# A change to a kernel

A Trainium2 kernel in raw Bass. Each change is traced through the code before it is run; then its result is given, and at the end why.

## The inputs

From the reference program:

~~~python
D_MODEL = 1024
BATCH = 1
SEQ = 512
DEPTH = 2
N_MIXERS = 2
N_NSA_LAYERS = (DEPTH + N_MIXERS - 1) // N_MIXERS
N_SSD_LAYERS = DEPTH // N_MIXERS
NSA_HEADS = 16
NSA_HEAD_DIM = 64
NSA_KV_GROUPS = 4
NSA_HEADS_PER_GROUP = NSA_HEADS // NSA_KV_GROUPS
COMP_BLOCK = 32
COMP_STRIDE = 16
COMP_HIDDEN = 256
SEL_BLOCK = 64
N_SELECT = 16
N_LOCAL_BLOCKS = 2
WINDOW = 512
N_BRANCHES = 3
WIN_Q_BLOCK = 128
SEL_Q_BLOCK = 16
NSA_Q_DIM = NSA_HEADS * NSA_HEAD_DIM
NSA_KV_DIM = NSA_KV_GROUPS * NSA_HEAD_DIM
NSA_PROJ_DIM = NSA_Q_DIM + 2 * N_BRANCHES * NSA_KV_DIM + NSA_HEADS * N_BRANCHES
SSD_EXPAND = 2
SSD_D_INNER = SSD_EXPAND * D_MODEL
SSD_HEAD_DIM = 64
SSD_HEADS = SSD_D_INNER // SSD_HEAD_DIM
SSD_GROUPS = 4
SSD_STATE = 128
SSD_CONV = 4
SSD_CHUNK = 128
SSD_CONV_DIM = SSD_D_INNER + 2 * SSD_GROUPS * SSD_STATE
SSD_PROJ_DIM = SSD_D_INNER + SSD_CONV_DIM + SSD_HEADS
FFN_HIDDEN = 2816
FFN_CONV = 3
RMS_EPS = 1e-6
NEG_INF = -1e30
SEL_FORCE = 1e9
DEPTH_2 = 1
CHUNK = 64
def setup_inputs(seed=0):
    out = dict(first_inputs(seed))
    for name, value in second_inputs(seed + 1).items():
        if name != "x":
            out[name + "_2"] = value
    return out
def setup_inputs(seed=0):
    import zlib
    import numpy as np
    out = dict(_drawn_inputs(seed))
    spreads = {}
    factors = {'ssd_conv_b': 3.601, 'ssd_d': 3.685, 'ada_b_2': 3.679, 'norm_gains_2': 8.0}
    for name, (base, spread) in spreads.items():
        noise = np.random.default_rng([zlib.crc32(name.encode()), seed]).standard_normal(out[name].shape)
        drawn = base * np.exp(spread * noise) if base else spread * noise
        out[name] = __import__('jax').numpy.asarray(drawn.astype(out[name].dtype))
    for name, factor in factors.items():
        out[name] = (out[name] * factor).astype(out[name].dtype)
    return out
~~~

## The kernel

This version passes the check below. Parts that the changes do not touch are left out, as marked.

~~~python
from contextlib import ExitStack
import numpy as np
import concourse.bass as bass
from concourse import mybir
F32 = mybir.dt.float32
F32R = mybir.dt.float32r
ALU = mybir.AluOpType
ACT = mybir.ActivationFunctionType
AX = mybir.AxisListType
P = 128
S = 512
NT = S // P
# ... lines 13 to 15 left out
KF = FH // P
# ... lines 17 to 20 left out
SH = 32
CH = 24
DT_AT = CH
NZ = 16
EPS = 1e-6
NEG = -1e30
QSCALE = HD ** -0.5
ADA_SLICE = 768
# ... lines 29 to 35 stand in the diff
SLOTS = 4
RAWS = 3
# ... lines 38 to 40 left out
PHASES = [
    ("NSA_IN", 21, WHOLE, LEAD), ("NSA_OUT", 8, WHOLE, LEAD), ("UP1", 44, WHOLE, LEAD), ("DOWN1", 8, THIRDS, 1),
    ("SSD_IN", 41, WHOLE, LEAD), ("SSD_OUT", 8, HALVES, 2), ("UP2", 44, WHOLE, LEAD), ("DOWN2", 8, THIRDS, 1),
    ("CONV_IN", 24, WHOLE, LEAD), ("CONV_OUT", 8, WHOLE, LEAD), ("UP3", 44, WHOLE, LEAD), ("DOWN3", 8, THIRDS, 1),
]
START, TILES, PARTS, FIRST = {}, {}, {}, {}
PANELS = []
# ... lines 48 to 63 left out
def panel(name, t, p=0):
    lead, parts = FIRST[name], len(PARTS[name])
    return START[name] + (p * lead + t if t < lead else t * parts + p)
# ... lines 67 to 78 left out
EV, MV = {}, {}
_n = 0
for _name, _k in [("NSA_IN", 17), ("UP1", 44), ("SSD_IN", 41), ("UP2", 44), ("CONV_IN", 24), ("UP3", 44)]:
    EV[_name] = _n
# ... lines 83 to 85 left out
    MV[_name] = _n
    _n += 8
(Q_NSA_PRE, Q_NSA_POST, Q_F1_PRE, Q_F1_POST, Q_SSD_PRE, Q_SSD_POST, Q_F2_PRE, Q_F2_POST,
 Q_CONV_PRE, Q_CONV_POST, Q_F3_PRE, Q_F3_POST) = range(12)
# ... lines 90 to 111 left out
USERS, TURN_AT, PACK_AT, SCORE_AT = [], {}, {}, {}
# ... lines 113 to 133 left out
def taken(c):
# ... lines 135 to 137 left out
class Chain:
# ... lines 139 to 144 left out
    def wait(self, value=None):
        self.eng.wait_ge(self.sem, self.n + self.off if value is None else value)
def build(nc, w8, w22, xT, params, heads, w_cmp, w_ada, out):
    with ExitStack() as ctx:
# ... lines 149 to 166 left out
        rstd_b = sb("rstd_b", [P, S])
        ssum = sb("ssum", [P, S])
        sqr = sb("sqr", [P, 2, S])
# ... lines 170 to 182 left out
        xhi = sb("xhi", [P, KD, S], F32R, at(0))
        xlo = sb("xlo", [P, KD, S], F32R, at(16))
        m_x = sb("m_x", [P, KD, S], F32, at(0))
        hid_hi = sb("hid_hi", [P, KF, S], F32R, at(32))
        hid_lo = sb("hid_lo", [P, KF, S], F32R, at(76))
        UP = 516
        upad = sb("upad", [P, 2, UP], F32, at(120))
        sg = sb("sg", [P, S], F32, at(124.125))
        hid = sb("hid", [P, S], F32, at(126.125))
        qb = sb("qb", [P, 8, S], F32, at(32))
        o_hi = sb("o_hi", [P, KD, S], F32R, at(32))
        o_lo = sb("o_lo", [P, KD, S], F32R, at(48))
# ... lines 195 to 223 left out
        yhi = sb("yhi", [P, NZ, S], F32R, at(48))
        ylo = sb("ylo", [P, NZ, S], F32R, at(16))
# ... lines 226 to 240 left out
        dw = sb("dw", [SH, 5, S], F32, at(102))
        cc = sb("cc", [P, KD, S], F32, at(32))
        cy = sb("cy", [P, KD, S], F32, at(48))
        yc_hi = sb("yc_hi", [P, KD, S], F32R, at(64))
        yc_lo = sb("yc_lo", [P, KD, S], F32R, at(80))
        m_conv = sb("m_conv", [P, KD, S], F32, at(96))
        cpad = sb("cpad", [P, UP], F32, at(112))
        cyt = sb("cyt", [P, 2, S], F32, at(115))
        bank = [ctx.enter_context(nc.psum_tensor(f"bank{k}", [P, 512], F32)) for k in range(8)]
# ... lines 250 to 256 left out
        s_lo = sem("weight_lo_made")
        s_pe = sem("panels_multiplied")
        s_ev = sem("in_tiles_taken")
        s_m = sem("out_tiles_taken")
# ... lines 261 to 271 left out
        s_last = sem("last_squares_made")
# ... lines 273 to 280 left out
        s_sg = sem("gates_silu")
        s_hid = sem("hidden_made")
# ... lines 283 to 295 left out
        s_sc = sem("scores_masked")
# ... lines 297 to 330 left out
        s_ein = sem("segments_made")
        s_ee = sem("segment_exps")
        s_xe = sem("spread_exps")
# ... lines 334 to 340 left out
        s_gb = sem("group_rstd_spread")
# ... lines 342 to 358 left out
        def out_done(eng, s):
            if s % 4 == 3:
                eng.wait_ge(s_xt, XT["NSA_OUT"] + s // 4 + 1)
            else:
                eng.wait_ge(s_ol, 3 * (s // 4) + s % 4 + 1)
        def turn_bank_free(eng, n):
            if n >= 2 and USERS[n - 2] == "turn":
                eng.wait_ge(s_tk, turns_to(n - 1))
            elif n >= 2:
                eng.wait_ge(s_csm, USERS[:n - 1].count("score"))
        def gates_of(t):
            at_ = 24 * (t // 4) + 3 * (t % 4)
# ... lines 371 to 376 stand in the diff
            def load(g):
                src, at_, off, nb = PANELS[g]
# ... lines 379 to 381 left out
                panel_of = w8[at_] if src == "w8" else w22[at_][:, off * P:(off + nb) * P]
                sp.dma_start(raw[g % RAWS][:, 0:nb * P], panel_of).then_inc(s_raw[g % RAWS], 16)
# ... lines 384 to 403 left out
        def _(pool):
# ... lines 405 to 426 left out
            def ada(half):
# ... lines 428 to 448 left out
            pool.wait_ge(s_pe, START["SSD_IN"] + 41)
# ... lines 450 to 458 left out
            for c in range(NT):
                tok = slice(c * P, (c + 1) * P)
                for g in range(4):
                    for u in (2 * g, 2 * g + 1) if c else ():
                        pool.wait_ge(s_xe, 8 * (c - 1) + u + 1)
# ... lines 464 to 478 left out
        def _(pe):
# ... lines 480 to 484 left out
            def stats_a(q):
                if q in ON_PE:
                    if q:
                        pe.wait_ge(s_ms, q)
                    for j in range(KD):
                        pe.wait_ge(s_sa, SQ_AT[q] + j + 1)
                        token_sums(sqr[:, j % 2, :], j == 0, j == KD - 1)                            .then_inc(s_pq if j < KD - 1 else s_stat, 1)
                    return
                if q in LAST:
                    pe.wait_ge(s_last, LAST[q])
                    token_sums(sqr[:, 0, :], False, True).then_inc(s_stat, 1)
                    return
                pe.wait_ge(s_sq, SUMMED[q])
                if q:
                    pe.wait_ge(s_ms, q)
                token_sums(ssum, True, True).then_inc(s_stat, 1)
# ... lines 501 to 506 left out
            def spread_ada(s):
                pe.wait_ge(s_ada_k, KD * (s + 1))
                if s:
                    pe.wait_ge(s_mod, s)
                for f in range(ADA_SLICE // P):
                    mm = pe.matmul(bank[6][:, 6 * s + f:6 * s + f + 1], ada_acc[:, s % 2, f * P:(f + 1) * P],
                                   ones[:, 0:1], start=True, stop=True)
                mm.then_inc(s_adap, 1)
            def product(bk, g, kb, k, last, hi, lo):
                w = g % SLOTS
                cols = slice(kb * P, (kb + 1) * P)
                pe.matmul(bk, whi[w][:, cols], hi[:, k, :], start=k == 0, stop=False)
                pe.matmul(bk, whi[w][:, cols], lo[:, k, :], start=False, stop=False)
# ... lines 520 to 534 stand in the diff
                            continue
                        pe.wait_ge(s_xt, XT[name] + off + kb + 1)
                        for t in range(lead):
                            if kb == 0:
                                pe.wait_ge(s_lo, panel(name, t, p) + 1)
                                if p == 0:
                                    bank_free(t)
                            mm = block_of(t, p, kb)
                            if kb == nb - 1:
# ... lines 544 to 556 stand in the diff
                                pe.wait_ge(s_sq, SUMMED[post])
# ... lines 558 to 563 stand in the diff
            pe.wait_ge(s_const, 1)
            for kb in range(KD):
                pe.wait_ge(s_xt, XT["NSA_IN"] + kb + 1)
                for c in range(3):
                    if kb == 0:
                        pe.wait_ge(s_lo, c + 1)
                    mm = product(psum_ap(c), c, kb, kb, kb == KD - 1, xhi, xlo)
                    if kb == KD - 1:
# ... lines 572 to 595 left out
            def compress_in(kv):
# ... lines 597 to 599 left out
                pe.wait_ge(s_ev, kv + 1)
# ... lines 601 to 609 left out
            pe.wait_ge(s_ev, taken(2))
            whole(GATES, 2)
            compress_in(1)
            pe.wait_ge(s_ev, taken(3))
# ... lines 614 to 621 left out
            pe.wait_ge(s_ev, taken(GATES))
# ... lines 623 to 634 left out
            pe.wait_ge(s_ev, taken(K_FIRST))
            whole(Q_FIRST, 3)
            whole(Q_FIRST + 1, 7)
            def scores(s):
                (t, qt), j = step_of(s), s // 16
                n = (qt + 1) * P
                if s % 4 == 0:
                    pe.wait_ge(s_ev, taken(Q_PANEL[t]))
                for r in range(2):
                    for a in range(2):
                        rows, g = slice(a * HD, (a + 1) * HD), 2 * r + a
                        if s:
                            pe.wait_ge(s_sc, 4 * (s - 1) + g + 1)
                        pe.matmul(bank[g][:, 0:n], qb[rows, t, qt * P:(qt + 1) * P], kb_[rows, r, j, 0:n],
                                  start=True, stop=True).then_inc(s_S, 1)
            def compressed_scores(t):
                pe.wait_ge(s_ev, taken(Q_PANEL[t]))
# ... lines 652 to 659 left out
            def turn(s, unit):
                qt, n = step_of(s)[1], TURN_AT[s] + unit
                turn_bank_free(pe, n)
                for k, g in enumerate(turned_units(s)[unit]):
                    pe.wait_ge(s_P, 4 * s + g + 1)
                    for kb in range(qt + 1):
                        at_ = (k * (qt + 1) + kb) * P
# ... lines 667 to 694 left out
            def filler(i):
                for c, kb in FILLER.get(i, ()):
                    if kb == 0:
                        pe.wait_ge(s_lo, c + 1)
                        pe.wait_ge(s_ev, taken(c - 1))
# ... lines 700 to 707 stand in the diff
                    pe.wait_ge(s_gelu, 4)
                    compressed_scores(0)
                if i + 2 < STEPS:
                    scores(i + 2)
                units = turned_units(i) if 0 <= i < STEPS else []
# ... lines 713 to 715 left out
                if i >= STEPS - 1:
                    for kb in range(3):
                        out_ahead(3 * (i - STEPS + 1) + kb)
# ... lines 719 to 721 left out
                    turn_compressed(i // 4)
                if i >= 0 and after_step(i) is not None:
# ... lines 724 to 737 stand in the diff
                for r in range(2):
                    mm = pe.transpose(bank[5][:, (2 * t + r) * SH:(2 * t + r + 1) * SH],
                                      dtt[:, r, t * P:(t + 1) * P], ident[0:SH, 0:SH])
# ... lines 741 to 743 left out
            pe.wait_ge(s_ev, EV["UP2"])
# ... lines 745 to 750 left out
            def turn_x(c, k):
                if c and k < 2:
                    pe.wait_ge(s_ein, 8 * c - 1 + k)
                    if c > 1:
                        pe.wait_ge(s_xe, 8 * (c - 1) - 1 + k)
# ... lines 756 to 767 left out
            def spread(G):
# ... lines 769 to 774 left out
                for v in range(2):
# ... lines 776 to 778 left out
                    if U >= 2:
                        pe.wait_ge(s_ein, U - 1)
                    if c and U - 8 >= 2:
                        pe.wait_ge(s_xe, U - 8 - 1)
# ... lines 783 to 849 left out
                    group_sums(G - 2)
            group_sums(4 * NT - 2)
            group_sums(4 * NT - 1)
            pe.wait_ge(s_gn, 2)
            pe.wait_ge(s_yk, 4 * NT)
            for g in range(4):
                for t in range(NT):
                    mm = pe.matmul(bank[2 + g if g < 3 else 6][:, t * P:(t + 1) * P],
# ... lines 858 to 881 stand in the diff
        def _(act):
            chain = Chain(act, s_act)
            def weight_hi(g):
                if g >= TOTAL:
                    return
                n = PANELS[g][3] * P
                act.wait_ge(s_raw[g % RAWS], 16 * (g // RAWS + 1))
                if g >= SLOTS:
                    act.wait_ge(s_pe, g - SLOTS + 1)
                act.activation(whi[g % SLOTS][:, 0:n], raw[g % RAWS][:, 0:n], ACT.Copy).then_inc(s_hi, 1)
# ... lines 892 to 894 left out
            def stats_keep(q):
                act.wait_ge(s_bc, q + 1)
                act.activation(rstd_b[:, :], bc_ps[:, :], ACT.Copy).then_inc(s_rb, 1)
            def square(src, j, used, used_at):
                if j >= 2:
                    act.wait_ge(used, used_at + j - 1)
                act.activation(sqr[:, j % 2, :], src, ACT.Square).then_inc(s_sa, 1)
            def project_out(name, m, q):
                n, parts = TILES[name], PARTS[name]
                chain(act.activation(small[:, 12:13], par[:, 0:1], ACT.Square))
                chain.wait()
                chain(act.activation(small[:, 13:14], small[:, 12:13], ACT.Sqrt))
                def panel_done(t, p):
# ... lines 908 to 920 stand in the diff
            def operands(name, gain, updated, squared, added):
                for j in range(KD):
                    if updated is not None:
                        act.wait_ge(s_h, updated + j + 1)
                    act.activation(xhi[:, j, :], h[:, j, :], ACT.Copy, scale=gain(j)).then_inc(s_xh, 1)
                weight_hi(START[name] + SLOTS - 1)
                for j in range(KD):
                    square(h[:, j, :], j, s_pa, added)
            def ffn_up(name, layer, hidden_before, q):
                st, ev = START[name], EV[name]
                def first_tap(c):
                    k = layer * 44 + c
                    act.wait_ge(s_ev, ev + c + 1)
                    act.activation(tmp[:, c % 2, :], upad[:, c % 2, 2:2 + S], ACT.Identity,
                                   scale=col("ffn_w", 3 * k + 2), bias=col("ffn_b", k)).then_inc(s_tap, 1)
                def post(c):
                    t = c // 2
                    if c % 2 == 0:
                        act.wait_ge(s_cg, layer * KF + t + 1)
                        act.activation(sg[:, :], tmp[:, 0, :], ACT.Silu).then_inc(s_sg, 1)
# ... lines 941 to 952 stand in the diff
            for j in range(KD):
                act.dma_start(h[:, j, :], xT[:, j, :]).then_inc(s_x[j], 16)
            act.wait_ge(s_gain, 16)
            for g in range(3):
                weight_hi(g)
                for j in ((0,), (1, 2), (3, 4, 5, 6, 7))[g]:
                    act.wait_ge(s_x[j], 16)
                    act.activation(xhi[:, j, :], h[:, j, :], ACT.Copy, scale=col("gains", j)).then_inc(s_xh, 1)
# ... lines 961 to 967 left out
            act.activation(csil[:, 0:1], csil[:, 0:1], ACT.Copy).then_inc(s_csil, 1)
# ... lines 969 to 975 left out
            for kv, dup in enumerate((dk, dv)):
                act.wait_ge(s_ev, taken(2 * kv + 1))
# ... lines 978 to 997 left out
            act.wait_ge(s_ev, taken(GATES))
# ... lines 999 to 1012 left out
            def keep_turned(s):
# ... lines 1014 to 1016 left out
                for u, gs in enumerate(turned_units(s)):
                    at_ = TURN_AT[s] + u
                    act.wait_ge(s_T, turns_to(at_ + 1))
# ... lines 1020 to 1022 left out
                if s % 4 == 0:
                    t, at_ = s // 4, PACK_AT[s // 4]
                    act.wait_ge(s_T, turns_to(at_ + 1))
                    if t >= 2:
                        act.wait_ge(s_pv, 4 * (t - 1))
                    act.activation(ptc[:, t % 2, :, :].rearrange("p a q -> p (a q)"), turn_bank(at_)[:, 0:2 * P],
                                   ACT.Copy).then_inc(s_tk, 1)
# ... lines 1030 to 1051 left out
            st = START["SSD_IN"]
            def ssd_tap(c):
                act.wait_ge(s_ev, EV["SSD_IN"] + c + 1)
# ... lines 1055 to 1058 left out
            def ssd_silu(c):
                if c > DT_AT:
                    act.wait_ge(s_ev, EV["SSD_IN"] + c + 1)
# ... lines 1062 to 1065 left out
                act.activation(dst, cacc[:, c % 2, :], ACT.Silu).then_inc(s_cv, 1)
            def softplus(part):
                if part == 0:
                    act.wait_ge(s_dt, 1)
                    act.activation(dw[:, 1, :], dw[:, 0, :], ACT.Abs).then_inc(s_dta, 1)
                    act.wait_ge(s_dta, 1)
                    act.activation(dw[:, 1, :], dw[:, 1, :], ACT.Exp, scale=-1.0).then_inc(s_dta, 1)
                    act.activation(hpar[:, 2:3], hpar[:, 1:2], ACT.Exp).then_inc(s_dta, 1)
# ... lines 1074 to 1085 stand in the diff
                elif c == DT_AT:
                    ssd_silu(c - 1)
# ... lines 1088 to 1092 left out
            def group_square(G):
# ... lines 1094 to 1097 left out
                act.activation(tmp[:, 1, :].rearrange("p (r l) -> p r l", r=4),
                               zb[:, 4 * g:4 * g + 4, c * P:(c + 1) * P], ACT.Square).then_inc(s_gq, 1)
            for G in range(4 * NT):
# ... lines 1101 to 1104 left out
                act.activation(cbuf[:, G % 2, :], bank[6][:, 0:P], ACT.Copy).then_inc(s_cbk, 1)
                for v in range(2):
                    U = 2 * G + v
                    act.wait_ge(s_ein, U + 1)
                    if c:
                        if U - 8 >= 4:
                            act.wait_ge(s_y, U - 3)
                        act.activation(xbuf[:, U % 4, :], bank[v][:, :], ACT.Exp).then_inc(s_xe, 1)
# ... lines 1113 to 1125 left out
            for j in range(NZ):
                act.wait_ge(s_hid, KF + j + 1)
                act.activation(yhi[:, j, :], zb[:, j, :], ACT.Copy).then_inc(s_xh, 1)
# ... lines 1129 to 1143 left out
            st = START["CONV_IN"]
            for c in range(24):
                weight_hi(st + c + SLOTS)
                if c >= 16:
                    act.wait_ge(s_hid, 2 * KF + NZ + KD + c - 16 + 1)
                    act.activation(yc_hi[:, c - 16, :], cyt[:, c % 2, :], ACT.Copy).then_inc(s_xh, 1)
            project_out("CONV_OUT", m_conv, Q_CONV_POST)
            modulated("UP3", Q_F3_PRE, 32, 3, 2 * KF + NZ + 2 * KD)
            base_t = 2 * KF + NZ + 3 * KD
            for c in range(44):
                if c % 2 == 0:
# ... lines 1155 to 1161 stand in the diff
                    act.wait_ge(s_hid, base_t + c // 2 + 1)
                    act.activation(hid_hi[:, c // 2, :], hid[:, :], ACT.Copy).then_inc(s_xh, 1)
            project_out("DOWN3", m_x, Q_F3_POST)
# ... lines 1165 to 1169 left out
        def _(dve):
            chain = Chain(dve, s_dve)
            def weight_lo(g):
                if g >= TOTAL:
                    return
                n = PANELS[g][3] * P
                dve.wait_ge(s_hi, g + 1)
                dve.tensor_tensor(wlo[g % SLOTS][:, 0:n], raw[g % RAWS][:, 0:n],
                                  whi[g % SLOTS][:, 0:n].bitcast(F32), ALU.subtract).then_inc(s_lo, 1)
# ... lines 1179 to 1195 left out
            def square_sums(squared, added):
                for j in range(1, KD):
# ... lines 1198 to 1201 left out
                    dve.tensor_tensor(ssum[:, :], first, sqr[:, j % 2, :], ALU.add).then_inc(s_pa, 1)
# ... lines 1203 to 1217 left out
            def keep_modulation(s):
                dve.wait_ge(s_adap, s + 1)
                dve.tensor_copy(mod[:, 6 * s:6 * s + 6], bank[6][:, 6 * s:6 * s + 6]).then_inc(s_mod, 1)
                if s % ADA_HALF < ADA_HALF - 1:
                    return
                f = s // ADA_HALF
                half = mod[:, 24 * f:24 * f + 24]
                dve.wait_ge(s_mod, s + 1)
                chain(dve.tensor_tensor(half, half, par[:, COL["ada_b"] + 24 * f:COL["ada_b"] + 24 * f + 24], ALU.add))
                chain.wait()
                g2 = par[:, COL["gains2"]:COL["gains2"] + 32].rearrange("p (a k) -> p a k", a=4)
                md = mod[:, :].rearrange("p (a k) -> p a k", a=6)
                chain(dve.tensor_scalar(gmod[:, 2 * f, :], md[:, 3 * f + 1, :], 1.0, None, ALU.add))
                chain(dve.tensor_tensor(gmod[:, 2 * f + 1, :], md[:, 3 * f + 2, :], g2[:, 2 * f + 1, :], ALU.mult))
                chain.wait()
                chain(dve.tensor_tensor(gmod[:, 2 * f, :], gmod[:, 2 * f, :], g2[:, 2 * f, :], ALU.mult))
                chain.wait()
            def project_out(name, m, q, ada=None):
                n, parts, mv = TILES[name], PARTS[name], MV[name]
                def panel_done(t, p):
                    g = panel(name, t, p)
                    if t == n - 1 and p == len(parts) - 1:
                        stats(q, D)
# ... lines 1241 to 1248 stand in the diff
                    mt = m[:, t, :]
                    if t == 0:
# ... lines 1251 to 1262 left out
            def ffn_up(name, layer, xt_at, tile_at, q):
                st, ev = START[name], EV[name]
                def lo_of(c):
                    t = c // 2
                    dve.wait_ge(s_xh, xt_at + t + 1)
                    dve.tensor_tensor(hid_lo[:, t, :], hid[:, :], hid_hi[:, t, :].bitcast(F32), ALU.subtract)\
# ... lines 1269 to 1275 stand in the diff
                    k = layer * 44 + c
                    dve.wait_ge(s_tap, layer * (44 + CH) + c + 1)
                    chain(dve.scalar_tensor_tensor(out=tmp[:, v, :], in0=upad[:, v, 1:1 + S],
# ... lines 1279 to 1281 left out
                    ins = dve.scalar_tensor_tensor(out=tmp[:, v, :], in0=upad[:, v, 0:S],
# ... lines 1283 to 1288 left out
                    else:
                        chain(ins)
# ... lines 1291 to 1307 stand in the diff
            for g in range(3):
                weight_lo(g)
                for j in ((0,), (1, 2), (3, 4, 5, 6, 7))[g]:
                    operand_lo("NSA_IN", j, lambda k: col("gains", k))
            weight_lo(3)
# ... lines 1313 to 1318 left out
            def nsa_take(c, b):
# ... lines 1320 to 1328 left out
                dve.tensor_tensor(dst, bank[b][0:rows, :], rstd_b[0:rows, :], ALU.mult).then_inc(s_ev, 1)
# ... lines 1330 to 1372 left out
            def masked(s):
# ... lines 1374 to 1376 left out
                for g in range(4):
                    dve.wait_ge(s_S, 4 * s + g + 1)
                    dve.tensor_tensor_reduce(pbuf[:, s % 3, g, 0:n], bank[g][:, 0:n], mbig[:, S - n:S], 1.0,
                                             -3e38, ALU.add, ALU.max, stat[:, b, g:g + 1]).then_inc(s_sc, 1)
                dve.wait_ge(s_sc, 4 * s + 4)
                dve.tensor_scalar(stat[:, b, 4:8], stat[:, b, 0:4], -QSCALE, None, ALU.mult).then_inc(s_nb, 1)
            def scaled(s):
# ... lines 1384 to 1388 left out
                at_ = 24 * (t // 4) + 3 * (t % 4) + 1
# ... lines 1390 to 1427 left out
            def out_low(s):
                if s % 4 == 3:
                    dve.wait_ge(s_xh, XT["NSA_OUT"] + s // 4 + 1)
# ... lines 1431 to 1464 left out
            st, ev = START["SSD_IN"], EV["SSD_IN"]
            chain(dve.memset(spad[:, 0:3], 0.0))
            chain.wait()
            def ssd_evacuate(c):
                dve.wait_ge(s_pe, st + c + 1)
                if c > DT_AT:
                    dve.wait_ge(s_cv, max(DT_AT, c - 2))
# ... lines 1472 to 1478 stand in the diff
                    ins = dve.scalar_tensor_tensor(
                        out=cacc[:, c % 2, :], in0=spad[:, tap:tap + S], scalar=col("ssd_w", 4 * c + tap),
# ... lines 1481 to 1487 left out
            def softplus(part):
                if part == 0:
                    dve.wait_ge(s_ev, ev + DT_AT + 1)
                    chain(dve.tensor_scalar(dw[:, 4, :], dw[:, 0, :], hpar[:, 0:1], None, ALU.add))
                    chain.wait()
                    dve.tensor_copy(dw[:, 0, :], dw[:, 4, :]).then_inc(s_dt, 1)
                elif part == 1:
                    dve.wait_ge(s_dta, 3)
                    dve.tensor_scalar(dw[:, 2, :], dw[:, 1, :], 1.0, None, ALU.add).then_inc(s_dt, 1)
                    dve.wait_ge(s_dt, 2)
                    chain(dve.tensor_scalar(dw[:, 4, :], dw[:, 2, :], 1.0, 1e-30, ALU.subtract, ALU.max))
                elif part == 2:
# ... lines 1500 to 1502 left out
                    dve.tensor_tensor(dw[:, 4, :], dw[:, 4, :], dw[:, 1, :], ALU.mult).then_inc(s_dt, 1)
                else:
# ... lines 1505 to 1507 left out
                    chain(dve.tensor_scalar(dw[:, 2, :], dw[:, 2, :], 1.0, None, ALU.is_equal))
                    chain.wait()
                    dve.tensor_tensor(dw[:, 2, :], dw[:, 2, :], dw[:, 1, :], ALU.mult).then_inc(s_dt, 1)
                    dve.wait_ge(s_dt, 4)
                    dve.tensor_tensor(dw[:, 3, :], dw[:, 3, :], dw[:, 2, :], ALU.add).then_inc(s_dt, 1)
                    dve.wait_ge(s_dt, 5)
                    dve.scalar_tensor_tensor(out=dtt[:, 0, :], in0=dw[:, 0, :], scalar=0.0, in1=dw[:, 3, :],
                                             op0=ALU.max, op1=ALU.add).then_inc(s_dt, 1)
# ... lines 1516 to 1533 stand in the diff
                elif c < DT_AT + 5:
                    softplus(c - DT_AT - 1)
            dve.wait_ge(s_dtp, 1)
            dve.tensor_copy(dtk[:, :, :, :].rearrange("p t r h -> p (t r h)"), bank[5][:, 0:NT * 2 * SH])\
# ... lines 1538 to 1555 left out
            def segments(G):
                c, g = G // 4, G % 4
                for v in range(2):
# ... lines 1559 to 1567 left out
                    ins.then_inc(s_ein, 1)
# ... lines 1569 to 1629 left out
            def y_lo(j):
                dve.wait_ge(s_xh, XT["SSD_OUT"] + j + 1)
                dve.tensor_tensor(ylo[:, j, :], zb[:, j, :], yhi[:, j, :].bitcast(F32), ALU.subtract)\
                    .then_inc(s_xt, 1)
            for j in range(NZ):
                g = j // 4
                dve.wait_ge(s_gb, g + 1)
                dve.scalar_tensor_tensor(out=zb[:, j, :], in0=zb[:, j, :], scalar=col("norm_w", j),
                                         in1=bank[2 + g if g < 3 else 6][:, :], op0=ALU.mult, op1=ALU.mult)\
                    .then_inc(s_hid, 1)
                if j:
                    y_lo(j - 1)
            y_lo(NZ - 1)
            project_out("SSD_OUT", m_x, Q_SSD_POST)
            update_ahead(Q_SSD_POST, m_x, lambda j: col("gains", 40 + j), "UP2", lambda j: col("gains", 48 + j),
                         3 * KD, 3 * (KD - 1))
            chain(dve.memset(upad[:, :, 0:2], 0.0))
            chain.wait()
            ffn_up("UP2", 1, XT["DOWN2"], KF, Q_F2_PRE)
# ... lines 1649 to 1671 left out
            st, ev = START["CONV_IN"], EV["CONV_IN"]
            def conv_low(t):
                dve.wait_ge(s_xh, XT["CONV_OUT"] + t + 1)
                dve.tensor_tensor(yc_lo[:, t, :], cyt[:, t % 2, :], yc_hi[:, t, :].bitcast(F32), ALU.subtract)\
                    .then_inc(s_xt, 1)
            for c in range(24):
# ... lines 1678 to 1688 stand in the diff
                        chain.wait()
                        chain(dve.scalar_tensor_tensor(out=cy[:, t, :], in0=cpad[:, tap:tap + S],
                                                       scalar=col("cw", 3 * t + tap), in1=cy[:, t, :],
                                                       op0=ALU.mult, op1=ALU.add))
                else:
# ... lines 1694 to 1700 stand in the diff
                    if t:
                        conv_low(t - 1)
                weight_lo(st + c + SLOTS)
            conv_low(7)
            project_out("CONV_OUT", m_conv, Q_CONV_POST)
            update(Q_CONV_POST, m_conv, lambda j: gmod[:, 1, j:j + 1])
            modulated(Q_F3_PRE, 1, "UP3")
            st, ev = START["UP3"], EV["UP3"]
            weight_lo(st + SLOTS - 1)
            def low3(t):
                dve.wait_ge(s_xh, XT["DOWN3"] + 1 + t)
                dve.tensor_tensor(hid_lo[:, t, :], hid[:, :], hid_hi[:, t, :].bitcast(F32), ALU.subtract)\
                    .then_inc(s_xt, 1)
            for c in range(44):
                if c % 2 == 0:
                    if c:
                        low3(c // 2 - 1)
                    dve.wait_ge(s_sg, 2 * KF + c // 2 + 1)
                    dve.tensor_copy(small[:, 28:29], rt[:, 0:1]).then_inc(s_ev, 1)
                else:
# ... lines 1721 to 1727 stand in the diff
                weight_lo(st + c + SLOTS)
            low3(21)
            project_out("DOWN3", m_x, Q_F3_POST)
            update(Q_F3_POST, m_x, lambda j: gmod[:, 3, j:j + 1])
# ... lines 1732 to 1798 left out
~~~

## The check

Each version is built for the chip and then run in the instruction-level simulator with its race detector on. The run must end, and the outputs must be finite and agree with the reference within bounds. A version can fail by a data race, a semaphore race, a deadlock, NaN or inf, wrong values, a read of memory that it has not written, or a refusal by the build. The simulator fills memory that was never written with NaN and refuses most reads of bytes that still belong to an earlier tile. The race detector takes semaphore waits and drains, with what follows from them, as order. Queue order serves between TensorE's matmuls and transposes, except in the row-tile case below; on another engine it does not order a compute instruction's write after an earlier compute instruction's read, whatever the distance. It also counts as data races, when nothing orders them, two engines on one PSUM bank and 32-partition quadrant, reads included; two matmuls from different row tiles of one tiling mode into one bank and quadrant; and two Pool instructions in which different Q7 cores both read or both write the same 16 partitions, the cores being counted from each operand's start partition. A wait on an engine's compute instruction covers its earlier compute instructions. Most reads of SBUF or PSUM bytes last written under another tensor's name are refused, padding included.

## Change 1, to the kernel above

~~~diff
--- before.py
+++ after.py
@@ -29,7 +29,9 @@
 ADA_SLICES = 6 * D // ADA_SLICE
 ADA_HALF = ADA_SLICES // 2
 ADA_RING = 3
-ADA_TILES = (3, 5, 6, 7)
+ADA_TILES = {(3, 0): 0, (5, 0): 1, (6, 0): 2, (7, 2): 3}
+IN_RING = (0, 1, 2, 3, 6, 7)
+OUT_RING = (2, 3, 0, 1)
 STEPS = 32
 QT_ORDER = (3, 2, 0, 1)
 LEAD = 3
@@ -371,6 +373,16 @@
             return slice(at_, at_ + 13, 12)
         def psum_ap(t):
             return bank[t][:, :]
+        def in_bank(c):
+            return bank[IN_RING[c % 6]]
+        def out_bank(t):
+            return bank[OUT_RING[t % 4]]
+        def in_ring_left(name, n):
+            last = {IN_RING[c % 6]: c for c in range(n)}
+            return [[(s_ev, EV[name] + last[OUT_RING[t]] + 1)] for t in range(4)]
+        def out_ring_left(name):
+            last = {OUT_RING[t % 4]: t for t in range(8)}
+            return [[(s_m, MV[name] + last[IN_RING[t]] + 1)] for t in range(4)] + [[], []]
         @block.sync
         def _(sp):
             sp.dma_start(par[:, 0:64], params[:, 0:64]).then_inc(s_gain, 16)
@@ -520,15 +532,17 @@
                 return pe.matmul(bk, wlo[w][:, cols], hi[:, k, :], start=False, stop=last)
             def gemm(name, hi, lo, taken, taken_at, q=None, freed=None, post=None, skip=0, only=None, ada=None):
                 lead, parts, n = FIRST[name], PARTS[name], TILES[name]
+                ring, at_ = (OUT_RING, out_bank) if name in MV else (IN_RING, in_bank)
                 def block_of(t, p, kb):
                     k = parts[p][0] + kb
-                    return product(psum_ap(t % 4), panel(name, t, p), kb, k,
+                    return product(at_(t)[:, :], panel(name, t, p), kb, k,
                                    k == parts[-1][0] + parts[-1][1] - 1, hi, lo)
                 def bank_free(t):
-                    if t >= 4:
-                        pe.wait_ge(taken, taken_at + t - 3)
-                    elif freed is not None:
-                        pe.wait_ge(freed[0], freed[1] + t)
+                    if t >= len(ring):
+                        pe.wait_ge(taken, taken_at + t - len(ring) + 1)
+                    else:
+                        for sem_, value in freed[t]:
+                            pe.wait_ge(sem_, value)
                 for p, (off, nb) in enumerate(parts):
                     for kb in range(nb):
                         if off + kb < skip or (only is not None and off + kb >= only):
@@ -544,13 +558,11 @@
                                 mm.then_inc(s_pe, 1)
                 if only is not None:
                     return
-                if q is not None:
-                    stats_a(q)
                 for t in range(lead, n):
-                    if ada is not None and t in ADA_TILES:
-                        spread_ada(ada + ADA_TILES.index(t))
                     bank_free(t)
                     for p, (off, nb) in enumerate(parts):
+                        if ada is not None and (t, p) in ADA_TILES:
+                            spread_ada(ada + ADA_TILES[t, p])
                         pe.wait_ge(s_lo, panel(name, t, p) + 1)
                         for kb in range(nb):
                             if post is not None and t == n - 1 and p == len(parts) - 1 and kb == nb // 2:
@@ -558,6 +570,8 @@
                                 pe.wait_ge(s_ms, post)
                                 token_sums(ssum, True, False)
                             if q is not None and t == lead and kb == nb // 2:
+                                stats_a(q)
+                            if q is not None and t == lead + 1 and kb == nb // 2:
                                 stats_b(q)
                             mm = block_of(t, p, kb)
                         mm.then_inc(s_pe, 1)
@@ -700,8 +714,9 @@
                     mm = product(psum_ap(7), c, kb, kb, kb == KD - 1, xhi, xlo)
                     if kb == KD - 1:
                         mm.then_inc(s_pe, 1)
+            scores_left = [[(s_sc, 4 * (STEPS - 1) + OUT_RING[t] + 1)] for t in range(4)]
             def out_ahead(kb):
-                gemm("NSA_OUT", o_hi, o_lo, s_m, MV["NSA_OUT"], skip=kb, only=kb + 1, freed=(s_sc, 4 * STEPS - 3))
+                gemm("NSA_OUT", o_hi, o_lo, s_m, MV["NSA_OUT"], skip=kb, only=kb + 1, freed=scores_left)
             pe.wait_ge(s_kv, 1)
             for i in range(-2, STEPS + 1):
                 if i == -2:
@@ -724,14 +739,15 @@
                     compressed_scores(after_step(i))
                 if i >= 1:
                     pv(i - 1)
-            gemm("NSA_OUT", o_hi, o_lo, s_m, MV["NSA_OUT"], post=Q_NSA_POST, skip=6)
+            gemm("NSA_OUT", o_hi, o_lo, s_m, MV["NSA_OUT"], post=Q_NSA_POST, skip=6,
+                 freed=scores_left)
             stats_a(Q_NSA_POST)
             stats_b(Q_NSA_POST)
-            gemm("UP1", xhi, xlo, s_ev, EV["UP1"], Q_F1_PRE, freed=(s_m, MV["NSA_OUT"] + 5))
-            gemm("DOWN1", hid_hi, hid_lo, s_m, MV["DOWN1"], freed=(s_ev, EV["UP1"] + 41), post=Q_F1_POST, ada=0)
+            gemm("UP1", xhi, xlo, s_ev, EV["UP1"], Q_F1_PRE, freed=out_ring_left("NSA_OUT"))
+            gemm("DOWN1", hid_hi, hid_lo, s_m, MV["DOWN1"], freed=in_ring_left("UP1", 44), post=Q_F1_POST, ada=0)
             stats_a(Q_F1_POST)
             stats_b(Q_F1_POST)
-            gemm("SSD_IN", xhi, xlo, s_ev, EV["SSD_IN"], Q_SSD_PRE, freed=(s_m, MV["DOWN1"] + 5))
+            gemm("SSD_IN", xhi, xlo, s_ev, EV["SSD_IN"], Q_SSD_PRE, freed=out_ring_left("DOWN1"))
             pe.wait_ge(s_dt, 8)
             pe.wait_ge(s_rb, KEPT[Q_SSD_PRE])
             for t in range(NT):
@@ -858,24 +874,24 @@
                                    gst[:, 2, 4 * g + t:4 * g + t + 1].to_broadcast([P, P]), ident[:, :],
                                    start=True, stop=True)
                 mm.then_inc(s_gb, 1)
-            gemm("SSD_OUT", yhi, ylo, s_m, MV["SSD_OUT"], post=Q_SSD_POST)
+            gemm("SSD_OUT", yhi, ylo, s_m, MV["SSD_OUT"], post=Q_SSD_POST, freed=[[]] * 4)
             stats_a(Q_SSD_POST)
             stats_b(Q_SSD_POST)
-            gemm("UP2", xhi, xlo, s_ev, EV["UP2"], Q_F2_PRE, freed=(s_m, MV["SSD_OUT"] + 5))
-            gemm("DOWN2", hid_hi, hid_lo, s_m, MV["DOWN2"], freed=(s_ev, EV["UP2"] + 41), post=Q_F2_POST,
+            gemm("UP2", xhi, xlo, s_ev, EV["UP2"], Q_F2_PRE, freed=out_ring_left("SSD_OUT"))
+            gemm("DOWN2", hid_hi, hid_lo, s_m, MV["DOWN2"], freed=in_ring_left("UP2", 44), post=Q_F2_POST,
                  ada=ADA_HALF)
             stats_a(Q_F2_POST)
             stats_b(Q_F2_POST)
             stats_a(Q_CONV_PRE)
             stats_b(Q_CONV_PRE)
-            gemm("CONV_IN", xhi, xlo, s_ev, EV["CONV_IN"], freed=(s_m, MV["DOWN2"] + 5))
-            gemm("CONV_OUT", yc_hi, yc_lo, s_m, MV["CONV_OUT"], freed=(s_ev, EV["CONV_IN"] + 21), post=Q_CONV_POST)
+            gemm("CONV_IN", xhi, xlo, s_ev, EV["CONV_IN"], freed=out_ring_left("DOWN2"))
+            gemm("CONV_OUT", yc_hi, yc_lo, s_m, MV["CONV_OUT"], freed=in_ring_left("CONV_IN", 24), post=Q_CONV_POST)
             stats_a(Q_CONV_POST)
             stats_b(Q_CONV_POST)
             stats_a(Q_F3_PRE)
             stats_b(Q_F3_PRE)
-            gemm("UP3", xhi, xlo, s_ev, EV["UP3"], freed=(s_m, MV["CONV_OUT"] + 5))
-            gemm("DOWN3", hid_hi, hid_lo, s_m, MV["DOWN3"], freed=(s_ev, EV["UP3"] + 41), post=Q_F3_POST)
+            gemm("UP3", xhi, xlo, s_ev, EV["UP3"], freed=out_ring_left("CONV_OUT"))
+            gemm("DOWN3", hid_hi, hid_lo, s_m, MV["DOWN3"], freed=in_ring_left("UP3", 44), post=Q_F3_POST)
             stats_a(Q_F3_POST)
             stats_b(Q_F3_POST)
         @block.scalar
@@ -908,13 +924,13 @@
                     g = panel(name, t, p)
                     if t == n - 1 and p == len(parts) - 1:
                         act.wait_ge(s_pe, g + 1)
-                        act.activation(sqr[:, 0, :], psum_ap(t % 4), ACT.Square).then_inc(s_last, 1)
+                        act.activation(sqr[:, 0, :], out_bank(t)[:, :], ACT.Square).then_inc(s_last, 1)
                         stats_root(q)
-                        act.activation(m[:, t, :], psum_ap(t % 4), ACT.Copy).then_inc(s_m, 1)
+                        act.activation(m[:, t, :], out_bank(t)[:, :], ACT.Copy).then_inc(s_m, 1)
                         return
                     if p == len(parts) - 1:
                         act.wait_ge(s_pe, g + 1)
-                        act.activation(m[:, t, :], psum_ap(t % 4), ACT.Copy).then_inc(s_m, 1)
+                        act.activation(m[:, t, :], out_bank(t)[:, :], ACT.Copy).then_inc(s_m, 1)
                     weight_hi(g + SLOTS)
                 for g in range(START[name], last_of(name) + 1):
                     panel_done(*PLACE[g])
@@ -941,12 +957,15 @@
                     else:
                         act.wait_ge(s_hid, hidden_before + t + 1)
                         act.activation(hid_hi[:, t, :], hid[:, :], ACT.Copy).then_inc(s_xh, 1)
+                weight_hi(st + SLOTS)
+                weight_hi(st + SLOTS + 1)
                 stats_root(q)
-                weight_hi(st + SLOTS)
+                weight_hi(st + SLOTS + 2)
                 stats_keep(q)
                 first_tap(0)
                 for c in range(1, 44):
-                    weight_hi(st + c + SLOTS)
+                    if c > 2:
+                        weight_hi(st + c + SLOTS)
                     first_tap(c)
                     post(c - 1)
                 post(43)
@@ -1074,12 +1093,15 @@
                 elif part == 2:
                     act.wait_ge(s_dt, 2)
                     act.activation(dw[:, 3, :], dw[:, 2, :], ACT.Ln).then_inc(s_dta, 1)
+            weight_hi(st + SLOTS)
+            weight_hi(st + SLOTS + 1)
             stats_root(Q_SSD_PRE)
-            weight_hi(st + SLOTS)
+            weight_hi(st + SLOTS + 2)
             stats_keep(Q_SSD_PRE)
             ssd_tap(0)
             for c in range(1, 41):
-                weight_hi(st + c + SLOTS)
+                if c > 2:
+                    weight_hi(st + c + SLOTS)
                 if c < DT_AT:
                     ssd_tap(c)
                     ssd_silu(c - 1)
@@ -1155,7 +1177,7 @@
                     act.wait_ge(s_pe, START["UP3"] + c + 1)
                     if c >= 2:
                         act.wait_ge(s_hid, base_t + c // 2)
-                    act.activation(sg[:, :], psum_ap(c % 4), ACT.Silu).then_inc(s_sg, 1)
+                    act.activation(sg[:, :], in_bank(c)[:, :], ACT.Silu).then_inc(s_sg, 1)
                     weight_hi(START["UP3"] + c + SLOTS)
                 else:
                     weight_hi(START["UP3"] + c + SLOTS)
@@ -1241,8 +1263,10 @@
                         dve.wait_ge(s_m, mv + KD)
                         return
                     weight_lo(g + SLOTS)
-                    if ada is not None and p == 0 and t in ADA_TILES:
-                        keep_modulation(ada + ADA_TILES.index(t))
+                    if ada is not None and (t, p + 1) in ADA_TILES and p + 1 < len(parts):
+                        keep_modulation(ada + ADA_TILES[t, p + 1])
+                    elif ada is not None and (t, p) in ADA_TILES:
+                        keep_modulation(ada + ADA_TILES[t, p])
                     if p < len(parts) - 1:
                         return
                     dve.wait_ge(s_m, mv + t + 1)
@@ -1269,7 +1293,7 @@
                         .then_inc(s_xt, 1)
                 def evacuate(c):
                     dve.wait_ge(s_pe, st + c + 1)
-                    dve.tensor_tensor(upad[:, c % 2, 2:2 + S], psum_ap(c % 4), rstd_b[:, :], ALU.mult)\
+                    dve.tensor_tensor(upad[:, c % 2, 2:2 + S], in_bank(c)[:, :], rstd_b[:, :], ALU.mult)\
                         .then_inc(s_ev, 1)
                 def convolve(c):
                     v = c % 2
@@ -1291,17 +1315,19 @@
                         dve.wait_ge(s_sg, layer * KF + c // 2 + 1)
                         chain.wait()
                         dve.tensor_tensor(hid[:, :], sg[:, :], tmp[:, 1, :], ALU.mult).then_inc(s_hid, 1)
+                weight_lo(st + SLOTS)
+                weight_lo(st + SLOTS + 1)
                 stats(q, D)
-                weight_lo(st + SLOTS)
+                weight_lo(st + SLOTS + 2)
                 dve.wait_ge(s_rb, KEPT[q])
                 evacuate(0)
                 evacuate(1)
-                weight_lo(st + SLOTS + 1)
                 convolve(0)
                 convolve(1)
                 for c in range(2, 44):
                     evacuate(c)
-                    weight_lo(st + c + SLOTS)
+                    if c > 2:
+                        weight_lo(st + c + SLOTS)
                     convolve(c)
                 lo_of(42)
             dve.wait_ge(s_gain, 16)
@@ -1472,7 +1498,7 @@
                     out_ = cacc[:, c % 2, :]
                 else:
                     out_ = spad[:, 3:3 + S]
-                dve.tensor_tensor(out_, psum_ap(c % 4), rstd_b[:, :], ALU.mult).then_inc(s_ev, 1)
+                dve.tensor_tensor(out_, in_bank(c)[:, :], rstd_b[:, :], ALU.mult).then_inc(s_ev, 1)
             def ssd_convolve(c):
                 dve.wait_ge(s_tap, 44 + c + 1)
                 for tap in (2, 1, 0):
@@ -1516,18 +1542,20 @@
                     dve.tensor_scalar(hpar[:, 3:4], hpar[:, 2:3], -1.0, None, ALU.mult).then_inc(s_dt, 1)
                     dve.wait_ge(s_dt, 7)
                     dve.tensor_scalar(dtt[:, 1, :], dtt[:, 0, :], hpar[:, 3:4], None, ALU.mult).then_inc(s_dt, 1)
+            weight_lo(st + SLOTS)
+            weight_lo(st + SLOTS + 1)
             stats(Q_SSD_PRE, D)
-            weight_lo(st + SLOTS)
+            weight_lo(st + SLOTS + 2)
             dve.wait_ge(s_rb, KEPT[Q_SSD_PRE])
             for c in range(41):
                 if c == DT_AT:
                     dve.wait_ge(s_pe, st + c + 1)
-                    dve.tensor_tensor(dw[:, 0, :], bank[c % 4][0:SH, :], rstd_b[0:SH, :], ALU.mult)\
+                    dve.tensor_tensor(dw[:, 0, :], in_bank(c)[0:SH, :], rstd_b[0:SH, :], ALU.mult)\
                         .then_inc(s_ev, 1)
                     weight_lo(st + c + SLOTS)
                     continue
                 ssd_evacuate(c)
-                if c:
+                if c > 2:
                     weight_lo(st + c + SLOTS)
                 if c < DT_AT:
                     ssd_convolve(c)
@@ -1678,11 +1706,11 @@
                 dve.wait_ge(s_pe, st + c + 1)
                 t = c % 8
                 if c < 8:
-                    dve.tensor_copy(cc[:, t, :], psum_ap(c % 4)).then_inc(s_ev, 1)
+                    dve.tensor_copy(cc[:, t, :], in_bank(c)[:, :]).then_inc(s_ev, 1)
                 elif c < 16:
                     dve.wait_ge(s_ev, ev + 8)
                     chain.wait()
-                    dve.tensor_tensor(cpad[:, 2:2 + S], psum_ap(c % 4), cc[:, t, :], ALU.mult).then_inc(s_ev, 1)
+                    dve.tensor_tensor(cpad[:, 2:2 + S], in_bank(c)[:, :], cc[:, t, :], ALU.mult).then_inc(s_ev, 1)
                     dve.wait_ge(s_ev, ev + c + 1)
                     chain(dve.tensor_scalar(cy[:, t, :], cpad[:, 2:2 + S], col("cw", 3 * t + 2), None, ALU.mult))
                     for tap in (1, 0):
@@ -1694,7 +1722,7 @@
                     chain.wait()
                     if t >= 2:
                         dve.wait_ge(s_xt, XT["CONV_OUT"] + t - 1)
-                    chain(dve.tensor_tensor(cyt[:, t % 2, :], psum_ap(c % 4), cy[:, t, :], ALU.mult))
+                    chain(dve.tensor_tensor(cyt[:, t % 2, :], in_bank(c)[:, :], cy[:, t, :], ALU.mult))
                     chain.wait()
                     dve.tensor_copy(small[:, 28:29], rt[:, 0:1]).then_inc(s_ev, 1)
                     dve.tensor_copy(small[:, 27:28], rt[:, 0:1]).then_inc(s_hid, 1)
@@ -1721,7 +1749,7 @@
                     dve.wait_ge(s_pe, st + c + 1)
                     if c > 1:
                         dve.wait_ge(s_xt, XT["DOWN3"] + c // 2)
-                    chain(dve.tensor_tensor(hid[:, :], psum_ap(c % 4), sg[:, :], ALU.mult))
+                    chain(dve.tensor_tensor(hid[:, :], in_bank(c)[:, :], sg[:, :], ALU.mult))
                     chain.wait()
                     dve.tensor_copy(small[:, 28:29], rt[:, 0:1]).then_inc(s_ev, 1)
                     dve.tensor_copy(small[:, 27:28], rt[:, 0:1]).then_inc(s_hid, 1)
~~~

### Trace

1. Hunks in diff order.
- Constants: `ADA_TILES` becomes a map from (tile, part) to slice. `IN_RING` = banks 0,1,2,3,6,7. `OUT_RING` = banks 2,3,0,1.
- Helpers: `in_bank`, `out_bank`, `in_ring_left`, `out_ring_left`, giving lists of (semaphore, value).
- `gemm`: the bank comes from the phase's ring; `bank_free` reads `freed[t]` for t below the ring length. `stats_a` moves to the middle of tile `lead`, `stats_b` to the middle of tile `lead + 1`. `spread_ada` is keyed by (t, p) and follows `bank_free`.
- NSA_OUT: `freed=scores_left`. Other calls get `out_ring_left`, `in_ring_left`, or, for SSD_OUT, `[[]] * 4`.
- ACT: `project_out` reads `out_bank(t)`; `ffn_up` and SSD_IN make two weight panels before `stats_root`, one more after it; UP3 reads `in_bank(c)`.
- DVE: `keep_modulation` placement, `weight_lo` order around `stats`, and all evacuations read `in_bank(c)`.

2. NSA_OUT start. `scores(s)` puts group g in bank g, and `masked` increments `s_sc` in order of g. Tile 0 uses bank 2 and waits 124+2+1 = 127; tile 1, bank 3, 128; tile 2, bank 0, 125; tile 3, bank 1, 126. Each value is the last score read of that very bank. From tile 4 on, the wait is `taken_at + t - 3`, the tile four back in the same bank. These values agree.

3. NSA_OUT to UP1. `out_ring_left` builds {2:4, 3:5, 0:6, 1:7}. UP1 tile 0 (bank 0) waits MV+7, tile 1 MV+8, tile 2 MV+5, tile 3 MV+6. ACT increments `s_m` on the copy out of that bank, and the earlier square of the last tile is on ACT too, so it is covered. Tile 6 reuses bank 0 and waits EV+1; tile 7 EV+2; tile 43 (43%6 = 1, bank 1) waits EV+38, which is tile 37's. Matches.

4. Can UP tiles 4 and 5, with empty lists, meet an unread bank 6 or 7? In SSD_IN after DOWN1, bank 6 was last read by `keep_modulation(3)` on DVE, at panel (7,1) in `project_out`. The SSD_IN operands come through `s_xt` from DVE instructions after that function, and `gemm` waits `s_xt` before tile 4. A wait on a DVE compute instruction covers DVE's earlier compute instructions. The NSA users of banks 6 and 7 are largely left out, so their last reads cannot be listed.

5. UP1 to DOWN1. With 44 tiles the last are bank 2: c=38, bank 3: 39, bank 0: 42, bank 1: 43, giving waits 39, 40, 43, 44. DOWN1 tile 0 is in bank 2 after EV+39: right. `spread_ada(0)` writes bank 6 at (3,0), after `bank_free(3)` has waited EV+44, so UP1's tile 40 in bank 6 has been read. For CONV_IN (24 tiles): bank 2: 20, bank 3: 21, bank 0: 18, bank 1: 19; these also correspond.

6. ada order. PE spreads before panels (3,0), (5,0), (6,0), (7,2). DVE keeps after panels (3,0), (5,0), (6,0), and for (7,2) at panel (7,1), since panel (7,2) returns early. Does DVE at (7,1) wait on something behind it? It waits `s_adap` 4, which PE issues before waiting for panel (7,2)'s `s_lo`; its own `weight_lo` at that panel came first. No cycle arises.

7. Moved statistics, possible cycle. Tile 3 of UP1 needs `s_lo` of panel st+3, already made by the operand phase. Its middle runs `stats_a`, which feeds ACT's `stats_root`. Before that ACT needs `weight_hi(st+4)` and `(st+5)`, waiting for `s_pe` st+1 and st+2: lead tiles 0 and 1, issued before. `stats_b` in tile 4 needs panel st+4, whose `weight_lo` stands before DVE's `stats`. After `stats_root`, `weight_hi(st+6)` needs `s_pe` st+3, tile 2. Tile 5 uses panel st+5, made, and bank 7. Tile 6 needs `evacuate(0)`, after `s_rb`. The chain moves forward. Panels +4, +5, +6 are each made once, and the loops resume at c=3 with st+7, so the counts of `s_hi` and `s_lo` hold. In SSD_IN, `if c > 2` likewise starts at st+7.

8. End of SSD_IN. PE then waits `s_ev` at `EV["UP2"]`, i.e. all 41 tiles taken, before the printed later SSD work; the dt transposes go to bank 5, outside the ring. Nothing is left in banks 6 or 7.

9. SSD_OUT, where the lists are empty. Who holds banks 2 and 3? PE writes the group rstd into `bank[2 + g if g < 3 else 6]`: group 0 in bank 2, group 1 in bank 3, group 2 in bank 4, group 3 in bank 6. DVE reads them as `in1=bank[2 + g if g < 3 else 6][:, :]` with `g = j // 4`: bank 2 for j=0..3, bank 3 for j=4..7.
Before the change, the two lead tiles (`("SSD_OUT", 8, HALVES, 2)`) went to banks 0 and 1. Banks 2 and 3 were written only after every `s_xt` of the phase, hence after all DVE reads. Now tile 0 is in bank 2 and tile 1 in bank 3.

10. Do other waits close it? At p=0, kb=0 PE waits `s_xt` at `XT[name] + 0 + 0 + 1`, then `s_lo` for panel 0, then `bank_free(0)`, which loops over `[]`. That `s_xt` increment is `y_lo(0)`. DVE order: stt j=0, stt j=1, `y_lo(0)`, stt j=2, `y_lo(1)`, stt j=3. So the wait covers reads j=0 and 1 only; the reads of bank 2 at j=2 and 3 are still to come. For bank 3 all four reads, j=4..7, are still ahead.
The `s_lo` wait: SSD_IN's last trip, c=40, makes panel st+44, the fourth SSD_OUT panel, so panel 0's was met long before the norm stage. `s_gb` orders DVE after PE's spread, not PE's next write after DVE. `s_hid` is waited by ACT, which feeds only `y_lo`.

11. Consequence. `product` at k=0 uses `start=True` and overwrites bank 2 while DVE is due to read group 0's rstd. PE write and DVE read of one bank and quadrant are unordered; the Trainium skill's PSUM page also says such an overlap is a collision, not arbitrated. Values for `zb` could be wrong too, but the unordered pair exists on every schedule.

12. Remaining places. UP2 waits MV+7, +8, +5, +6 on SSD_OUT as in step 3. UP3 and DOWN3 reads use the writer's bank. Operands remain PSUM reads by ACT or DVE with one PSUM input, which is legal.

13. Weighing: the only fault found is at SSD_OUT's lead tiles. It lies after NSA and SSD_IN, where the printed waits hold. The expected first failure is a data race between PE's matmul into bank 2 and DVE's `scalar_tensor_tensor` reading bank 2 at j=2.

Verdict before the run: it fails with a data race (chance of passing: 4 in 100).

### Result

The version failed with a data race.

~~~text
PsumBankConflict: PSUM bank conflict (core 0): PE WRITE(bank2) and the earlier DVE READ(bank2) both use PSUM bank 2, partitions 0-31, and nothing orders them: the earlier instruction is DVE instruction #1479 and engine PE is only synchronized with DVE instructions through #1476.
Prior Instruction I-18016 : DVE TensorScalarPtr wait:S[group_rstd_spread]>=1 out=[dt.float32@zb_111_set+1536:[[8192, 128], [1, 512]]] in=[dt.float32@zb_111_set+1536:[[8192, 128], [1, 512]], dt.float32@par_67_set+587:[[968, 128], [1, 1]], dt.float32@bank2_set:[[512, 128], [1, 512]]] op0=AluOpType.mult reverse0=False op1=AluOpType.mult reverse1=False apply_transpose=False is_tensor_scalar_addr=False is_scalar_tensor_tensor=True is_tensor_tensor_scan=False negate_second_output=False  update:S[hidden_made]++1
Current Instruction I-7738 :  PE Matmult wait:S[weight_lo_made]>=139 out=[dt.float32@bank2_set:[[512, 128], [1, 512]]] in=[dt.float32r@yhi_112_set:[[8192, 128], [1, 512]], dt.float32r@whi2_55_set:[[1024, 128], [1, 128]]] start_tensor_calc=True stop_tensor_calc=False tile_size=(128, 128) tile_position=(0, 0) 
~~~

## Trying a fix

Steps 9 to 11 found this fault. In the message, `zb_111_set+1536` is j=3, the last reader of bank 2, as DVE #1479; PE's matmul is covered only through #1476, which fits `y_lo(0)`. Bank 3 has the same gap: reads j=4..7. Repair: wait on `s_hid` for each bank's last read.

~~~diff
--- before.py
+++ after.py
@@ -875,5 +875,6 @@
                                    start=True, stop=True)
                 mm.then_inc(s_gb, 1)
-            gemm("SSD_OUT", yhi, ylo, s_m, MV["SSD_OUT"], post=Q_SSD_POST, freed=[[]] * 4)
+            gemm("SSD_OUT", yhi, ylo, s_m, MV["SSD_OUT"], post=Q_SSD_POST,
+                 freed=[[(s_hid, KF + 4)], [(s_hid, KF + 8)], [], []])
             stats_a(Q_SSD_POST)
             stats_b(Q_SSD_POST)
~~~

ACT's wait `s_hid` at `KF + j + 1` fixes the base, so `KF + 4` covers j=3 and `KF + 8` covers j=7. DVE's norm loop needs `s_gb`, already issued by PE, and ACT's `yhi` copies, which need only `s_hid`; no cycle appears. Banks 0 and 1 open after every operand, as step 9 notes for later tiles. The remaining risk is a fault in UP2 or later that this race hid, chiefly over banks 6 and 7, whose left-out users cannot be listed. Chance of passing: 90 in 100.

The patched version passed the check.

The pass confirms that the two `s_hid` waits close the race and that no later fault stood behind it in the check; the patched version was not run on a chip. It cures the fault, with each wait at its bank's last read. It gives up overlap: tile 1 waits for j=7 at kb=0, which holds back all later SSD_OUT products too. The pass tests both waits together, so the bank 3 wait is not proven alone.

## Why change 1 failed

The deciding rule is the check's: two engines on one PSUM bank and quadrant need order between them. Before the change, `psum_ap(t % 4)` put the lead tiles in banks 0 and 1, and banks 2 and 3 came only after every `s_xt` wait. A chip could be harmed too (not run): by the Trainium skill's PSUM page the overlap raises a collision, and `start=True` overwrites rstd still needed.

The trace in hindsight. Step 10 decided it: the first `s_xt` increment covers only the reads at j=0 and 1. Step 9 supplied the bank overlap, from the lead count of 2 in the `SSD_OUT` entry, the order in `OUT_RING` and the banks of the rstd spread.

One miss is in step 13: "reading bank 2 at j=2". The message names the read at j=3; the one at j=2 is equally unordered, and step 10 had listed both.

The recounted waits in steps 2, 3, 5 and 7 agree with the code. Step 4 left the NSA users of banks 6 and 7 open because their lines are left out. The patched version's pass settles that for the check only.

To carry over. When a matmul phase is given a new PSUM bank order, list, for each tile that is the first of the phase in its bank, the earlier accesses of that bank by other engines, including reads of statistics spread there by a helper matmul. Each engine's last such access must be ordered before the tile's first write, by a wait of its own or by one already made; a wait for the first operand made from the bank need not cover it.
